# A change to a kernel

A Trainium2 kernel in raw Bass. Each change is traced through the code before it is run; then its result is given, and at the end why.

## The inputs

From the reference program:

~~~python
D_MODEL = 1024
BATCH = 1
SEQ = 1024
DEPTH = 1
HEAD_DIM = 64
N_HEADS_SB = 4
N_HEADS_DIL = 4
N_HEADS_FOX = 4
W_SB = N_HEADS_SB * HEAD_DIM
W_DIL = N_HEADS_DIL * HEAD_DIM
W_FOX = N_HEADS_FOX * HEAD_DIM
CONV_WIDTH = D_MODEL - W_SB - W_DIL - W_FOX
N_CONV_GROUPS = 4
CONV_K = 3
DIL_PATTERNS = ((128, 1), (512, 4), (2048, 16))
BLOCK_Q = 128
REL_BUCKETS = 32
REL_MAX_DIST = 2048
D_FF = ((8 * D_MODEL + 3 * 256 - 1) // (3 * 256)) * 256
PROJ_WIDTH = 3 * W_SB + 3 * W_DIL + 3 * W_FOX + 3 * CONV_WIDTH + N_HEADS_FOX
DN_ALPHA = (2 * DEPTH) ** 0.25
DN_BETA = (8 * DEPTH) ** -0.25
LN_EPS = 1e-5
kernel_name = "hybrid_parallel_sb_dilated_fox_shortconv"
_drawn_inputs = setup_inputs
def setup_inputs(seed: int = 0) -> dict:
    key = jax.random.key(seed)
    ks = jax.random.split(key, 13)
    f32 = jnp.float32
    nrm = lambda k, shape, s: jax.random.normal(k, shape, f32) * s
    return {
        "x": jax.random.normal(ks[0], (BATCH, SEQ, D_MODEL), f32),
        "w_in": nrm(ks[1], (DEPTH, D_MODEL, PROJ_WIDTH), D_MODEL ** -0.5),
        "f_bias": 1.0 + nrm(ks[2], (DEPTH, N_HEADS_FOX), 0.1),
        "conv_w": nrm(ks[3], (DEPTH, CONV_K, CONV_WIDTH), CONV_K ** -0.5),
        "w_out": nrm(ks[4], (DEPTH, D_MODEL, D_MODEL), D_MODEL ** -0.5 * DN_BETA),
        "rel_bias": nrm(ks[5], (REL_BUCKETS, N_HEADS_DIL), 0.1),
        "ln1_g": 1.0 + nrm(ks[6], (DEPTH, D_MODEL), 0.02),
        "ln1_b": nrm(ks[7], (DEPTH, D_MODEL), 0.02),
        "w_gate": nrm(ks[8], (DEPTH, D_MODEL, D_FF), D_MODEL ** -0.5),
        "w_up": nrm(ks[9], (DEPTH, D_MODEL, D_FF), D_MODEL ** -0.5),
        "w_down": nrm(ks[10], (DEPTH, D_FF, D_MODEL), D_FF ** -0.5 * DN_BETA),
        "ln2_g": 1.0 + nrm(ks[11], (DEPTH, D_MODEL), 0.02),
        "ln2_b": nrm(ks[12], (DEPTH, D_MODEL), 0.02),
    }
def setup_inputs(seed=0):
    import zlib
    import numpy as np
    out = dict(_drawn_inputs(seed))
    spreads = {}
    factors = {'f_bias': 53.888, 'rel_bias': 8.0, 'ln1_b': 2.751, 'ln2_g': 8.015, 'ln2_b': 8.174}
    for name, (base, spread) in spreads.items():
        noise = np.random.default_rng([zlib.crc32(name.encode()), seed]).standard_normal(out[name].shape)
        drawn = base * np.exp(spread * noise) if base else spread * noise
        out[name] = __import__('jax').numpy.asarray(drawn.astype(out[name].dtype))
    for name, factor in factors.items():
        out[name] = (out[name] * factor).astype(out[name].dtype)
    return out
~~~

## The kernel

This version passes the check below. Parts that the changes do not touch are left out, as marked.

~~~python
from contextlib import ExitStack
import concourse.bass as bass
import numpy as np
from concourse import mybir
F32 = mybir.dt.float32
F32R = mybir.dt.float32r
BF16 = mybir.dt.bfloat16
ACT = mybir.ActivationFunctionType
ALU = mybir.AluOpType
P = 128
S = 1024
D = 1024
KC = D // P
ST = S // P
HALF = 512
HD = 64
SCALE = HD ** -0.5
FF = 2816
FC = FF // P
GROUPS = FC // 2
PAIRED = (GROUPS - 3) // 2
GATES = 4
W_KIND = 3 * 256
CONV0 = 3 * W_KIND
GATE0 = CONV0 + 3 * 256
ALPHA = 2.0 ** 0.25
EPS = 1e-5
MASKED = 1e30
BUCKETS, MAX_DIST = 32, 2048
SB, DIL, FOX = 0, 1, 2
VW = 192
TAB = 1279
TOEP = 1152
def bucket_starts():
    d = np.arange(S)
    exact = BUCKETS // 2
    nf = np.maximum(d, 1).astype(np.float32)
    large = exact + (np.log(nf / np.float32(exact)) / np.float32(np.log(MAX_DIST / exact))
                     * np.float32(BUCKETS - exact)).astype(np.int32)
    b = np.where(d < exact, d, np.minimum(large, BUCKETS - 1))
    return [(int(k), int(np.argmax(b == k))) for k in range(BUCKETS) if (b == k).any()]
def layer(nc, x, w_in, f_bias, conv_w, w_out, rel_bias, ln1_g, ln1_b, w_gate, w_up, w_down,
          ln2_g, ln2_b, out):
    x, out = x[0], out[0]
    w_in, w_out, w_gate, w_up, w_down = w_in[0], w_out[0], w_gate[0], w_up[0], w_down[0]
    qk_scr = nc.dram_tensor("qk_scr", [6, 2, P, 2, S], F32, kind="Internal").ap()
    v_scr = nc.dram_tensor("v_scr", [6, P, 2, ST, VW], F32, kind="Internal").ap()
    tab_scr = nc.dram_tensor("tab_scr", [4, TAB], F32, kind="Internal").ap()
    cum_scr = nc.dram_tensor("cum_scr", [4, S], F32, kind="Internal").ap()
    X_Q = 2 * ST
    KIND_Q = 12
    PROJ_UNITS = 6 * 3
    CONV_ORDER = [("b", 0), ("c", 0), ("b", 1), ("h", 0), ("c", 1), ("h", 1), ("f", 0)]
    CONV_COL = {"b": CONV0, "c": CONV0 + 256, "h": CONV0 + 512}
    STEPS = [(pr, h, g) for pr in range(6) for h in range(2) for g in (0, 2, 1, 3)]
    NS = len(STEPS)
    CUM = [0]
    for _, _, g in STEPS:
        CUM.append(CUM[-1] + g + 1)
    QUANTA = [(s, j) for s in range(NS) for j in range(STEPS[s][2] + 1)]
    TILES = [(s, a) for s in range(2, NS) for a in range(2)]
    def on_dve(s, a):
        return kind(s) == SB and STEPS[s][2] >= 2 and a == 1
    def finished(s, a, dve):
        return sum(on_dve(r, b) == dve for r in range(s + 1) for b in range(2) if (r, b) <= (s, a))
    def start(s, a):
        return CUM[s - 2] + min(a, STEPS[s - 2][2])
    def kind(s):
        return STEPS[s][0] // 2
    def width(s):
        return (2 * STEPS[s][2] + 2) * P
    persistent, early, attn, late = ExitStack(), ExitStack(), ExitStack(), ExitStack()
    with persistent:
        def sb(stack, name, shape, dt=F32):
            return stack.enter_context(nc.sbuf_tensor(name, shape, dt))
        def sem(name):
            return persistent.enter_context(nc.semaphore(name))
        act_hi = sb(persistent, "act_hi", [P, KC, S], F32R)
        act_lo = sb(persistent, "act_lo", [P, KC, S], F32R)
        ident = sb(persistent, "ident", [P, P])
        ident_bf = sb(persistent, "ident_bf", [P, P], BF16)
        eps_t = sb(persistent, "eps_t", [P, 1])
        to_attn = ExitStack()
        q_st, kh_st, kl_st, v_t = [], [], [], []
        def stacks(stack, par):
            for lst, nm in ((q_st, "q_st"), (kh_st, "kh_st"), (kl_st, "kl_st")):
                lst.append([sb(stack, f"{nm}{par}{h}", [P, S], F32R) for h in range(2)])
            v_t.append(sb(stack, f"v_t{par}", [P, 2, ST, VW], F32R))
        stacks(to_attn, 0)
        conv_out = sb(to_attn, "conv_out", [P, 2, S])
        masks = sb(to_attn, "masks", [P, 2, 2, 256], BF16)
        raw = sb(early, "raw", [P, 3, D])
        w_hi = sb(early, "w_hi", [P, 3, D], F32R)
        w_lo = sb(early, "w_lo", [P, 3, D], F32R)
        stg = sb(early, "stg", [P, 4, 2, HALF], F32R)
        stg_v = sb(early, "stg_v", [P, 2, 2, 2, 2, VW], F32R)
        scratch = sb(early, "scratch", [P, 4, D])
        conv_u = sb(early, "conv_u", [P, S + 2])
        gate_f = sb(early, "gate_f", [GATES, S])
        gate_e = sb(early, "gate_e", [GATES, S])
        conv_wt = sb(early, "conv_wt", [P, 3, 2])
        rel_t = sb(early, "rel_t", [4, BUCKETS])
        fb_t = sb(early, "fb_t", [4, 1])
# ... lines 104 to 107 left out
        rest = [sb(attn, f"rest{n}", [P, 2, S]) for n in range(2)]
        pt_hi = sb(attn, "pt_hi", [P, 3, 2, 256], F32R)
        pt_lo = sb(attn, "pt_lo", [P, 3, 2, 256], F32R)
        bias_t = sb(attn, "bias_t", [P, 2, TOEP])
        negmax = sb(attn, "negmax", [P, 8])
        den = sb(attn, "den", [P, 8])
        rden = sb(attn, "rden", [P, 8])
# ... lines 115 to 130 left out
        psA = persistent.enter_context(nc.psum_tensor("psA", [P, 4, HALF], F32))
        psB = persistent.enter_context(nc.psum_tensor("psB", [P, 4, HALF], F32))
# ... lines 133 to 137 left out
        q_done, q_hi, q_lo = sem("q_done"), sem("q_hi"), sem("q_lo")
        stored_qk = [sem(f"stored_qk{i}") for i in range(4)]
        stored_v = [sem(f"stored_v{i}") for i in range(2)]
        gap_zeroed = sem("gap_zeroed")
        tab_ready, tab_stored = sem("tab_ready"), sem("tab_stored")
        conv_done, conv_act, conv_dve = sem("conv_done"), sem("conv_act"), sem("conv_dve")
        conv_ready = sem("conv_ready")
        gate_step = sem("gate_step")
        cum_ready, cum_stored = sem("cum_ready"), sem("cum_stored")
        qkv_loaded = [sem("qkv_loaded0"), sem("qkv_loaded1")]
        bias_loaded = [sem("bias_loaded0"), sem("bias_loaded1")]
        z_ready, z_read_act, z_read_dve = sem("z_ready"), sem("z_read_act"), sem("z_read_dve")
        exp_done, rden_ready, probs_ready = sem("exp_done"), sem("rden_ready"), sem("probs_ready")
        probs_ready_dve = sem("probs_ready_dve")
        rest_scanned = sem("rest_scanned")
        pt_ready, pt_hi_done, pt_lo_done = sem("pt_ready"), sem("pt_hi_done"), sem("pt_lo_done")
        pv_done, o_hi, o_lo = sem("pv_done"), sem("o_hi"), sem("o_lo")
        conv_split = sem("conv_split")
        raw3_loaded = [sem(f"raw3_loaded{i}") for i in range(3)]
        w3hi_ready, w3lo_ready = sem("w3hi_ready"), sem("w3lo_ready")
# ... lines 158 to 166 left out
        def in_unit(col):
            return w_in[:, col].rearrange("(k p) n -> p k n", p=P)
        def as_chunks(slot):
            return slot.rearrange("p (k n) -> p k n", k=KC)
        block = persistent.enter_context(nc.Block())
        @block.sync
        def _(sp):
# ... lines 174 to 180 left out
            QK_COL = [0, 256, 128, 384]
            def load_qk(col, slot):
                sp.dma_start(as_chunks(raw[:, slot, :]), in_unit(col)).then_inc(raw_loaded[slot], 16)
            def load_v(kind_i, half, slot):
                rows = w_in[half * HALF:(half + 1) * HALF, bass.ds(kind_i * W_KIND + 512, 256)]
                sp.dma_start(raw[:, slot, :].rearrange("p (k n) -> p k n", k=4),
                             rows.rearrange("(k p) n -> p k n", p=P)).then_inc(raw_loaded[slot], 16)
# ... lines 188 to 197 left out
            with sp.Fori(0, 3) as i:
                for c in range(6):
# ... lines 200 to 215 left out
                    elif c == 5:
                        for v in range(4):
                            sp.wait_ge(q_lo, 12 * i + (X_Q + 8 + v + 1))
                            for pr in range(2):
                                sp.dma_start(
                                    v_scr[bass.ds(2 * i + pr, 1), :, :, 2 * v:2 * v + 2, :]
                                    .rearrange("a p t s n -> (a p) t (s n)"),
                                    stg_v[:, v % 2, :, pr, :, :].rearrange("p t s n -> p t (s n)").bitcast(F32))\
                                  .then_inc(stored_v[v % 2], 16)
            for c in range(3, 7):
                u = PROJ_UNITS + c
# ... lines 227 to 242 left out
            def load_pair(pr):
                par = pr % 2
                for h in range(2):
                    for which, part, stride, dst in ((0, 0, S, q_st), (1, 0, 0, kh_st), (1, 1, 0, kl_st)):
                        at = ((pr * 2 + which) * P + h * HD) * 2 * S + part * S
                        sp.dma_start(dst[par][h][:, :].bitcast(F32),
                                     bass.AP(qk_scr.tensor, at, [[stride, 2], [2 * S, HD], [1, S]]))\
                          .then_inc(qkv_loaded[par], 16)
                sp.dma_start(v_t[par][:, :, :, :].bitcast(F32), v_scr[pr]).then_inc(qkv_loaded[par], 16)
            def load_bias(hd):
                if hd < 8:
                    src = bass.AP(tab_scr.tensor, (hd - 4) * TAB, [[1, P], [1, TOEP]])
                    dst = bias_t[:, hd % 2, :]
                else:
                    src = bass.AP(cum_scr.tensor, (hd - 8) * S, [[0, P], [1, S]])
                    dst = bias_t[:, hd % 2, 0:S]
                sp.dma_start(dst, src).then_inc(bias_loaded[hd % 2], 16)
            load_pair(0)
            sp.wait_ge(tab_stored, 16)
            sp.wait_ge(cum_ready, 1)
            sp.dma_start(cum_scr, gate_e[:, :]).then_inc(cum_stored, 16)
            sp.wait_ge(cum_stored, 16)
            sp.wait_ge(conv_ready, 4)
# ... lines 266 to 268 left out
            for pr in range(2, 6):
                sp.wait_ge(pv_done, CUM[8 * (pr - 1)])
                load_pair(pr)
                for hd in (2 * pr, 2 * pr + 1) if pr > 2 else ():
                    sp.wait_ge(z_read_dve, 8 * (hd - 2 - 4) + 8)
                    load_bias(hd)
            sp.wait_ge(pv_done, CUM[8 * 5])
            def slot_free(u):
                if isinstance(u, int) and u < 3:
                    return
                sp.wait_ge(w3hi_ready, u - 2)
                sp.wait_ge(w3lo_ready, u - 2)
# ... lines 281 to 295 left out
            def load_gu(u, slot, w, chunk):
                slot_free(u)
                sp.dma_start(as_chunks(raw3[:, slot, :]),
                             w[:, bass.ds(chunk * P, P)].rearrange("(k p) n -> p k n", p=P))\
                  .then_inc(raw3_loaded[slot], 16)
            def load_dn(u, slot, chunk):
                slot_free(u)
                sp.dma_start(raw3[:, slot, :], w_down[bass.ds(chunk * P, P), :])\
                  .then_inc(raw3_loaded[slot], 16)
# ... lines 305 to 307 left out
            def load_group(it, j):
                at = 12 + 6 * j
                load_gu(12 * it + at, at % 3, w_gate, 4 * it + (2 * j + 2))
                load_gu(12 * it + (at + 1), (at + 1) % 3, w_up, 4 * it + (2 * j + 2))
                load_dn(12 * it + (at + 2), (at + 2) % 3, 4 * it + 2 * j)
                load_dn(12 * it + (at + 3), (at + 3) % 3, 4 * it + (2 * j + 1))
                load_gu(12 * it + (at + 4), (at + 4) % 3, w_gate, 4 * it + (2 * j + 3))
                load_gu(12 * it + (at + 5), (at + 5) % 3, w_up, 4 * it + (2 * j + 3))
# ... lines 316 to 337 left out
        def _(pool):
            pool.memset(ident[:, :], 0.0).then_inc(consts_ready, 1)
            pool.wait_ge(consts_ready, 1)
            pool.affine_select(out=ident[:, :], in_=ident[:, :], compare_op=ALU.not_equal, fill=1.0,
                               base=0, pattern=[[-1, P]], channel_multiplier=1).then_inc(consts_ready, 1)
            pool.memset(stg_v[:, :, :, :, :, HD:P].rearrange("p s t r k n -> p (s t r k) n").bitcast(F32),
                        0.0).then_inc(gap_zeroed, 1)
            pool.memset(conv_u[:, 0:2], 0.0).then_inc(gap_zeroed, 1)
            pool.memset(eps_t[:, :], EPS).then_inc(gap_zeroed, 1)
            pool.wait_ge(consts_ready, 2)
            pool.tensor_copy(ident_bf[:, :], ident[:, :]).then_inc(consts_ready, 1)
            pool.memset(masks[:, :, :, :].rearrange("p a b n -> p (a b n)"), 0.0).then_inc(consts_ready, 1)
            pool.wait_ge(consts_ready, 4)
            for strict in range(2):
                for a in range(2):
# ... lines 353 to 356 left out
            def split_lo(u, slot, n_loaded):
                pool.wait_ge(raw_loaded[slot], n_loaded)
                pool.wait_ge(whi_ready, u + 1)
                pool.tensor_tensor(w_lo[:, slot, :], raw[:, slot, :], w_hi[:, slot, :].bitcast(F32),
                                   ALU.subtract).then_inc(wlo_ready, 1)
            with pool.Fori(0, 3) as i:
                for c in range(6):
# ... lines 364 to 367 left out
            for ch in range(2):
                pool.wait_ge(q_hi, X_Q + 3 * KIND_Q + ch + 1)
                pool.tensor_tensor(act_lo[:, 6 + ch, :], conv_out[:, ch, :],
                                   act_hi[:, 6 + ch, :].bitcast(F32), ALU.subtract).then_inc(conv_split, 1)
            def probabilities(s, a):
                t, W = 2 * s + a, width(s)
                p = probs[s % 3][:, a, 0:W]
                if kind(s) == SB:
                    pool.wait_ge(rest_scanned, t + 1)
                    pool.tensor_tensor(p[:, 0:W - 1], p[:, 0:W - 1], rest[s % 2][:, a, 1:W], ALU.mult)\
                        .then_inc(probs_ready, 1)
                else:
                    pool.wait_ge(rden_ready, t - 32 + 1)
                    pool.tensor_tensor(p, p, rden[:, t % 8:t % 8 + 1].broadcast_to([P, W]), ALU.mult)\
                        .then_inc(probs_ready, 1)
            def split3_lo(u, slot, n_loaded):
                pool.wait_ge(raw3_loaded[slot % 3], n_loaded)
                pool.wait_ge(w3hi_ready, u + 1)
                pool.tensor_tensor(w3_lo[:, slot, :], raw3[:, slot % 3, :], w3_hi[:, slot, :].bitcast(F32),
                                   ALU.subtract).then_inc(w3lo_ready, 1)
            for s in range(NS):
                for a in range(2):
                    if not on_dve(s, a):
                        probabilities(s, a)
            for u in range(12):
                split3_lo(u, u % 6, 16 * (u // 3 + 1))
            with pool.Fori(0, PAIRED) as it:
                for c in range(12):
# ... lines 396 to 399 left out
        def _(act):
            def split_hi(slot, n_loaded):
                act.wait_ge(raw_loaded[slot], n_loaded)
                act.activation(w_hi[:, slot, :], raw[:, slot, :], ACT.Copy).then_inc(whi_ready, 1)
            for Q in range(X_Q):
                st, h = divmod(Q, 2)
# ... lines 406 to 410 left out
                   .then_inc(q_hi, 1)
            for c in (1, 2):
                split_hi(c, 16)
            act.wait_ge(gap_zeroed, 1)
            with act.Fori(0, 3) as i:
                for c in range(6):
                    if c < 4:
                        for n in range(2):
                            Q = 2 * c + n
# ... lines 420 to 424 left out
                    elif c == 5:
                        for v in range(4):
                            act.wait_ge(q_done, 12 * i + (X_Q + 8 + v + 1))
                            if v >= 2:
                                act.wait_ge(stored_v[v % 2], 64 * i + 32)
                            for pr in range(2):
                                op = act.activation(
                                    stg_v[:, v % 2, 0, pr, :, :]
                                    .rearrange("p s (w n) -> p s w n", n=HD)[:, :, 0:3:2, :],
                                    psA[:, v, :].rearrange("p (s r w n) -> p s r w n", s=2, r=2, w=2)
                                    [:, :, pr, :, :], ACT.Copy)
                            op.then_inc(q_hi, 1)
# ... lines 437 to 443 left out
            for c, (what, ch) in enumerate(CONV_ORDER):
                for n in range(2):
# ... lines 446 to 455 left out
                    act.activation(conv_b[:, ch, cols] if what == "b" else conv_c[:, cols], bank,
                                   ACT.Copy).then_inc(conv_act, 1)
                if c + 3 < len(CONV_ORDER):
                    u = PROJ_UNITS + c + 3
# ... lines 460 to 462 left out
            def softmax_part(s, a):
                t, W = 2 * s + a, width(s)
                p = probs[s % 3][:, a, 0:W]
                if kind(s) == SB:
                    z = psA[:, 2 * a:2 * a + 2, :].rearrange("p b n -> p (b n)")[:, 0:W]
                    if s >= 3:
                        act.wait_ge(pt_ready, CUM[s - 2])
                    elif s == 2:
                        act.wait_ge(conv_split, 2)
                    act.wait_ge(z_ready, t + 1)
                    act.activation(p, z, ACT.Sigmoid, scale=-1.0)
                    if s >= 2:
                        if on_dve(s - 2, a):
                            act.wait_ge(probs_ready_dve, finished(s - 2, a, True))
                        else:
                            act.wait_ge(probs_ready, finished(s - 2, a, False))
                    act.activation(rest[s % 2][:, a, 0:W], z, ACT.Sigmoid).then_inc(z_read_act, 1)
                else:
                    act.wait_ge(z_read_dve, t - 32 + 1)
                    act.activation(p, p, ACT.Exp, bias=negmax[:, t % 8:t % 8 + 1], scale=-1.0,
                                   accum_out=den[:, t % 8:t % 8 + 1]).then_inc(exp_done, 1)
            def transposed_hi(s, j):
                k = CUM[s] + j
                act.wait_ge(pt_ready, k + 1)
                if k >= 3:
                    act.wait_ge(pv_done, k - 2)
                act.activation(pt_hi[:, k % 3, :, :].rearrange("p b n -> p (b n)"), psB[:, k % 2, :],
                               ACT.Copy).then_inc(pt_hi_done, 1)
            def mixed_hi(s):
                pr, h, g = STEPS[s]
                act.wait_ge(pv_done, CUM[s + 1])
                lanes = slice(h * HD, (h + 1) * HD)
                act.activation(act_hi[lanes, pr, g * 256:(g + 1) * 256], psB[lanes, 2 + s % 2, 0:256],
                               ACT.Copy).then_inc(o_hi, 1)
            def split3_hi(slot, n_loaded):
                act.wait_ge(raw3_loaded[slot % 3], n_loaded)
                act.activation(w3_hi[:, slot, :], raw3[:, slot % 3, :], ACT.Copy).then_inc(w3hi_ready, 1)
            for s in range(2):
                for a in range(2):
                    softmax_part(s, a)
                if s == 0:
                    for ch in range(2):
                        act.wait_ge(conv_ready, 2 * ch + 2)
                        act.activation(act_hi[:, 6 + ch, :], conv_out[:, ch, :], ACT.Copy)\
                           .then_inc(q_hi, 1)
            act.activation(gate_e[:, :], gate_f[:, :], ACT.Abs).then_inc(gate_step, 1)
            act.wait_ge(gate_step, 3)
            act.activation(gate_e[:, :], gate_e[:, :], ACT.Exp, scale=-1.0).then_inc(gate_step, 1)
            act.wait_ge(gate_step, 4)
            act.activation(gate_e[:, :], gate_e[:, :], ACT.Ln, bias=1.0).then_inc(gate_step, 1)
            for k, (s, j) in enumerate(QUANTA):
                transposed_hi(s, j)
                for r, a in TILES:
                    if start(r, a) + (0 if kind(r) == SB else 1) == k:
                        softmax_part(r, a)
                for r in range(NS):
                    if CUM[r + 1] + 1 == k:
                        mixed_hi(r)
                if CUM[NS - 2] <= k < CUM[NS - 2] + 3:
                    split3_hi(k - CUM[NS - 2], 16)
            mixed_hi(NS - 1)
            def split3(u):
                if u >= 6:
                    act.wait_ge(wo_done, ST if u < 10 else 2 * ST)
                split3_hi(u % 6, 16 * (u // 3 + 1))
            def ln_root(n, st):
                act.wait_ge(ln_stats, n + 1)
                act.activation(std[:, st % 2, 0:1], mv[:, st % 2, 1:2], ACT.Sqrt, bias=eps_t[:, 0:1])\
                   .then_inc(ln_std, 1)
            def x1_hi_part(st):
                for h in range(2):
                    q = 2 * st + h
                    act.wait_ge(x1_t, q + 1)
                    act.activation(act_hi[:, 4 * h:4 * h + 4, st * P:(st + 1) * P],
                                   psB[:, q % 4, :].rearrange("p (k n) -> p k n", k=4), ACT.Copy)\
                       .then_inc(x1_hi, 1)
                act.activation(y[:, st, :], y[:, st, :], ACT.Copy, scale=ALPHA).then_inc(x1_scaled, 1)
            for u in range(3, 10):
                split3(u)
# ... lines 542 to 546 left out
            for u in range(10, 14):
                split3(u)
            def gated_unit(n_gu, par, ch):
                for n in range(2):
                    act.wait_ge(gu_done, n_gu + n + 1)
                    act.activation(silu_t[:, n, :], psA[:, 2 * n, :], ACT.Silu).then_inc(silu_done, 1)
                for n in range(2):
                    act.wait_ge(h_done, n_gu + n + 1)
                    act.activation(h_hi[:, par, ch, n * HALF:(n + 1) * HALF], h_t[:, n, :], ACT.Copy)\
                       .then_inc(hhi_done, 1)
            gated_unit(0, 0, 0)
            gated_unit(2, 0, 1)
            def group(it, j):
                for m in range(3):
                    for c in range(2):
                        u = 12 + 6 * j + 2 * m + 2 + c
                        split3_hi(u % 6, 64 * it + 16 * (u // 3 + 1))
                    if m != 1:
                        gated_unit(8 * it + (4 + 4 * j + m), (j + 1) % 2, m // 2)
# ... lines 566 to 576 left out
        def _(dve):
            chained = [0]
            def chain(op):
                chained[0] += 1
                op.then_inc(dve_step, 1)
                dve.wait_ge(dve_step, chained[0])
            for Q in range(X_Q):
# ... lines 584 to 586 left out
                dve.tensor_tensor(act_lo[part], psA[:, Q % 4, :].rearrange("p (k n) -> p k n", k=4),
                                  act_hi[part].bitcast(F32), ALU.subtract).then_inc(q_lo, 1)
            tab = conv_out[0:4].rearrange("p a n -> p (a n)")[:, 0:TAB]
            base = conv_u[0:4, 2:2 + S]
# ... lines 591 to 602 left out
                chain(dve.tensor_scalar(tab[:, lo + TAB - S:hi + 1 + TAB - S:step], base[:, lo:hi + 1:step],
                                        -float(np.log(count)), None, ALU.add))
            dve.memset(base, 0.0).then_inc(tab_ready, 1)
            dve.wait_ge(gap_zeroed, 1)
            with dve.Fori(0, 3) as i:
                for c in range(4):
                    for n in range(2):
                        Q = 2 * c + n
# ... lines 611 to 619 left out
                for v in range(4):
                    dve.wait_ge(q_hi, 12 * i + (X_Q + 8 + v + 1))
                    for pr in range(2):
                        heads = [stg_v[:, v % 2, part, pr, :, :]
                                 .rearrange("p s (w n) -> p s w n", n=HD)[:, :, 0:3:2, :]
                                 for part in range(2)]
                        op = dve.tensor_tensor(
                            heads[1], psA[:, v, :].rearrange("p (s r w n) -> p s r w n", s=2, r=2, w=2)
                            [:, :, pr, :, :], heads[0].bitcast(F32), ALU.subtract)
                    op.then_inc(q_lo, 1)
            dve.wait_ge(tab_stored, 16)
            dve.wait_ge(gap_zeroed, 3)
            n_act = {("c", 0): 2, ("c", 1): 6}
            for c, (what, ch) in enumerate(CONV_ORDER):
                if what != "h":
# ... lines 635 to 652 left out
            def scores_min(s, a):
# ... lines 654 to 664 left out
                dve.wait_ge(z_ready, t + 1)
                dve.wait_ge(pt_ready, CUM[s - 2])
                if g == 0 and a == 0:
                    dve.wait_ge(bias_loaded[hd % 2], 16 * ((hd - 4) // 2 + 1))
# ... lines 669 to 672 left out
            def shares(s, a):
                t, W = 2 * s + a, width(s)
                if kind(s) == SB:
                    r = rest[s % 2][:, a, 0:W]
                    dve.wait_ge(z_read_act, t + 1)
                    dve.tensor_tensor_scan(r[:, ::-1], r[:, ::-1], r[:, ::-1], 1.0, ALU.mult, ALU.bypass)\
                       .then_inc(rest_scanned, 1)
                    if on_dve(s, a):
                        p = probs[s % 3][:, a, 0:W - 1]
                        dve.wait_ge(rest_scanned, t + 1)
                        dve.tensor_tensor(p, p, r[:, 1:W], ALU.mult).then_inc(probs_ready_dve, 1)
                else:
                    c = slice(t % 8, t % 8 + 1)
                    dve.wait_ge(exp_done, t - 32 + 1)
                    dve.reciprocal(rden[:, c], den[:, c]).then_inc(rden_ready, 1)
            def transposed_lo(s, j):
                k = CUM[s] + j
                dve.wait_ge(pt_hi_done, k + 1)
                dve.tensor_tensor(pt_lo[:, k % 3, :, :].rearrange("p b n -> p (b n)"), psB[:, k % 2, :],
                                  pt_hi[:, k % 3, :, :].rearrange("p b n -> p (b n)").bitcast(F32),
                                  ALU.subtract).then_inc(pt_lo_done, 1)
            def mixed_lo(s):
                pr, h, g = STEPS[s]
                dve.wait_ge(o_hi, s + 1)
                lanes = slice(h * HD, (h + 1) * HD)
                dve.tensor_tensor(act_lo[lanes, pr, g * 256:(g + 1) * 256], psB[lanes, 2 + s % 2, 0:256],
                                  act_hi[lanes, pr, g * 256:(g + 1) * 256].bitcast(F32), ALU.subtract)\
                   .then_inc(o_lo, 1)
            for s in range(2):
                for a in range(2):
                    shares(s, a)
# ... lines 704 to 708 left out
            for k, (s, j) in enumerate(QUANTA):
# ... lines 710 to 715 left out
                        shares(r, a)
                for r in range(NS):
                    if CUM[r + 1] + 1 == k:
                        mixed_lo(r)
            mixed_lo(NS - 1)
            ln_chained = [0]
            def ln_chain(op):
                ln_chained[0] += 1
                op.then_inc(ln_step, 1)
                dve.wait_ge(ln_step, ln_chained[0])
            def ln_moments(st):
                for n in range(2):
                    op = dve.bn_stats(stats[:, st % 2, n, :], y[:, st, n * HALF:(n + 1) * HALF])
                ln_chain(op)
                dve.bn_aggr(mv[:, st % 2, :], stats[:, st % 2, :, :]).then_inc(ln_stats, 1)
            def ln_finish(n, st, parts=1):
                dve.wait_ge(ln_std, n + 1)
                dve.wait_ge(ln_stats, n + 1)
                ln_chain(dve.reciprocal(std[:, st % 2, 1:2], std[:, st % 2, 0:1]))
                yt = y[:, st, :]
                ln_chain(dve.scalar_tensor_tensor(out=yt, in0=yt, scalar=mv[:, st % 2, 0:1],
                                                  in1=gb[:, 0, :], op0=ALU.subtract, op1=ALU.mult))
                for part in range(parts):
                    cols = slice(part * D // parts, (part + 1) * D // parts)
                    dve.scalar_tensor_tensor(out=yt[:, cols], in0=yt[:, cols], scalar=std[:, st % 2, 1:2],
                                             in1=gb[:, 1, cols], op0=ALU.mult, op1=ALU.add)\
                       .then_inc(ln_done, 1)
            def x1_lo_part(st):
                for h in range(2):
                    q = 2 * st + h
                    part = (slice(None), slice(4 * h, 4 * h + 4), slice(st * P, (st + 1) * P))
                    dve.wait_ge(x1_hi, q + 1)
                    dve.tensor_tensor(act_lo[part], psB[:, q % 4, :].rearrange("p (k n) -> p k n", k=4),
                                      act_hi[part].bitcast(F32), ALU.subtract).then_inc(psb_drained, 1)
# ... lines 750 to 768 left out
            def gated_unit(n_gu, par, ch):
                for n in range(2):
                    dve.wait_ge(silu_done, n_gu + n + 1)
                    if not (isinstance(n_gu, int) and n_gu == 0):
                        dve.wait_ge(hlo_done, n_gu + (n - 1))
                    dve.tensor_tensor(h_t[:, n, :], psA[:, 2 * n + 1, :], silu_t[:, n, :], ALU.mult)\
                       .then_inc(h_done, 1)
                for n in range(2):
                    cols = slice(n * HALF, (n + 1) * HALF)
                    dve.wait_ge(hhi_done, n_gu + n + 1)
                    dve.tensor_tensor(h_lo[:, par, ch, cols], h_t[:, n, :],
                                      h_hi[:, par, ch, cols].bitcast(F32), ALU.subtract).then_inc(hlo_done, 1)
            def add_down(n_dn, st, nh):
                q = 2 * st + nh
                dve.wait_ge(dn_done, n_dn + q + 1)
                yp = y[:, st, nh * HALF:(nh + 1) * HALF]
                dve.tensor_tensor(yp, yp, psB[:, q % 4, :], ALU.add).then_inc(psb_drained, 1)
# ... lines 786 to 788 left out
            def group(it, j):
                gated_unit(8 * it + (4 + 4 * j), (j + 1) % 2, 0)
                for q in range(16):
                    add_down(32 * it + 16 * j, q // 2, q % 2)
                gated_unit(8 * it + (4 + 4 * j + 2), (j + 1) % 2, 1)
# ... lines 794 to 812 left out
        def _(pe):
            def product(dst, w, v, first, last):
                pe.matmul(dst, w[0], v[0], start=first, stop=False)
                pe.matmul(dst, w[0], v[1], start=False, stop=False)
                return pe.matmul(dst, w[1], v[0], start=False, stop=last)
            def act_cols(k, cols):
                return act_hi[:, k, cols], act_lo[:, k, cols]
# ... lines 820 to 831 left out
            def unit_w(slot):
                return [as_chunks(w[:, slot, :]) for w in (w_hi, w_lo)]
            def feature_major(dst, slot, n):
                w = unit_w(slot)
                for k in range(KC):
                    op = product(dst, (w[0][:, k, :], w[1][:, k, :]),
                                 act_cols(k, slice(n * HALF, (n + 1) * HALF)), k == 0, k == KC - 1)
                return op
            pe.wait_ge(q_lo, X_Q)
            with pe.Fori(0, 3) as i:
                for c in range(4):
                    pe.wait_ge(wlo_ready, 6 * i + (c + 1))
                    for n in range(2):
                        Q = 2 * c + n
# ... lines 846 to 898 left out
            def transposes(s, j):
# ... lines 900 to 905 left out
                for a in range(2):
                    if j == 0:
                        if on_dve(s, a):
                            pe.wait_ge(probs_ready_dve, finished(s, a, True))
                        else:
                            pe.wait_ge(probs_ready, finished(s, a, False))
                    for b in range(2):
                        kb = 2 * j + b
# ... lines 914 to 916 left out
            def values(s, j):
                pr, h, g = STEPS[s]
                k = CUM[s] + j
                if j == 0 and s >= 2:
                    pe.wait_ge(o_lo, s - 1)
                pe.wait_ge(pt_lo_done, k + 1)
                for b in range(2):
                    v = [v_t[pr % 2][:, part, 2 * j + b, h * HD:h * HD + P] for part in range(2)]
                    op = product(psB[:, 2 + s % 2, 0:256], v, (pt_hi[:, k % 3, b, :], pt_lo[:, k % 3, b, :]),
                                 j == 0 and b == 0, j == g and b == 1)
                op.then_inc(pv_done, 1)
            for s in range(2):
                for a in range(2):
# ... lines 930 to 939 left out
            pe.wait_ge(conv_split, 2)
            pe.wait_ge(o_lo, NS)
            pe.wait_ge(z_read_dve, 64)
            def x1_transposes(st):
                pe.wait_ge(ln_done, st + 1)
                for h in range(2):
                    q = 2 * st + h
                    if q >= 4:
                        pe.wait_ge(psb_drained, q - 3)
                    for k in range(4):
                        c = 4 * h + k
                        op = pe.transpose(psB[:, q % 4, k * P:(k + 1) * P], y[:, st, c * P:(c + 1) * P],
                                          ident[:, :])
                    op.then_inc(x1_t, 1)
# ... lines 954 to 969 left out
            def gated_part(slot, n, m):
                w = [as_chunks(t[:, slot + m, :]) for t in (w3_hi, w3_lo)]
                for k in range(KC):
                    op = product(psA[:, 2 * n + m, :], (w[0][:, k, :], w[1][:, k, :]),
                                 act_cols(k, slice(n * HALF, (n + 1) * HALF)), k == 0, k == KC - 1)
                return op
            def gate_up(u, slot, n_gu, halves=range(2)):
                pe.wait_ge(w3lo_ready, u + 2)
                for n in halves:
                    if not (isinstance(n_gu, int) and n_gu == 0):
                        pe.wait_ge(h_done, n_gu + (n - 1))
                    gated_part(slot, n, 0)
                    gated_part(slot, n, 1).then_inc(gu_done, 1)
            def down(u, slot, n_dn, par, n_h):
                pe.wait_ge(w3lo_ready, u + 2)
                pe.wait_ge(hlo_done, n_h)
                for q in range(16):
                    st, nh = divmod(q, 2)
                    pe.wait_ge(psb_drained, n_dn + (X_Q + q - 3))
                    for ch in range(2):
                        w = [t[:, slot + ch, nh * HALF:(nh + 1) * HALF] for t in (w3_hi, w3_lo)]
                        cols = slice(st * P, (st + 1) * P)
                        op = product(psB[:, q % 4, :], (h_hi[:, par, ch, cols], h_lo[:, par, ch, cols]), w,
                                     ch == 0, ch == 1)
                    op.then_inc(dn_done, 1)
# ... lines 995 to 1004 left out
            def group(it, j):
                at = 12 + 6 * j
                gate_up(12 * it + at, 0, 8 * it + (4 + 4 * j))
                down(12 * it + (at + 2), 2, 32 * it + 16 * j, j % 2, 8 * it + (4 + 4 * j))
                gate_up(12 * it + (at + 4), 4, 8 * it + (4 + 4 * j + 2))
# ... lines 1010 to 1015 left out
            def last_down(q, ch):
                st, nh = divmod(q, 2)
                slot, par, c = (4, 5, 0, 1)[ch], 1 - ch // 2, ch % 2
                w = [t[:, slot, nh * HALF:(nh + 1) * HALF] for t in (w3_hi, w3_lo)]
                cols = slice(st * P, (st + 1) * P)
                return product(psB[:, q % 4, :], (h_hi[:, par, c, cols], h_lo[:, par, c, cols]), w,
                               ch == 0, ch == 3)
# ... lines 1023 to 1038 left out
_NAMES = ["x", "w_in", "f_bias", "conv_w", "w_out", "rel_bias", "ln1_g", "ln1_b", "w_gate", "w_up",
          "w_down", "ln2_g", "ln2_b"]
def kernel(**inputs):
# ... lines 1042 to 1047 left out
    for name in _NAMES:
        a = _np.ascontiguousarray(inputs[name])
        arrays[f"in_{name}"] = a
        args.append(nc.dram_tensor(f"in_{name}", a.shape, _mybir.dt.from_np(a.dtype),
                                   kind="ExternalInput").ap())
    args.append(nc.dram_tensor("out_x", (1, S, D), F32, kind="ExternalOutput").ap())
# ... lines 1054 to 1057 left out
~~~

## The check

Each version is built for the chip and then run in the instruction-level simulator with its race detector on. The run must end, and the outputs must be finite and agree with the reference within bounds. A version can fail by a data race, a semaphore race, a deadlock, NaN or inf, wrong values, a read of memory that it has not written, or a refusal by the build. The simulator fills memory that was never written with NaN and refuses most reads of bytes that still belong to an earlier tile.

## Change 1, to the kernel above

~~~diff
--- before.py
+++ after.py
@@ -28,7 +28,7 @@
 MASKED = 1e30
 BUCKETS, MAX_DIST = 32, 2048
 SB, DIL, FOX = 0, 1, 2
-VW = 192
+VW = 4 * HD
 TAB = 1279
 TOEP = 1152
 def bucket_starts():
@@ -44,7 +44,7 @@
     x, out = x[0], out[0]
     w_in, w_out, w_gate, w_up, w_down = w_in[0], w_out[0], w_gate[0], w_up[0], w_down[0]
     qk_scr = nc.dram_tensor("qk_scr", [6, 2, P, 2, S], F32, kind="Internal").ap()
-    v_scr = nc.dram_tensor("v_scr", [6, P, 2, ST, VW], F32, kind="Internal").ap()
+    v_scr = nc.dram_tensor("v_scr", [6, P, ST, VW], F32, kind="Internal").ap()
     tab_scr = nc.dram_tensor("tab_scr", [4, TAB], F32, kind="Internal").ap()
     cum_scr = nc.dram_tensor("cum_scr", [4, S], F32, kind="Internal").ap()
     X_Q = 2 * ST
@@ -85,19 +85,19 @@
         def stacks(stack, par):
             for lst, nm in ((q_st, "q_st"), (kh_st, "kh_st"), (kl_st, "kl_st")):
                 lst.append([sb(stack, f"{nm}{par}{h}", [P, S], F32R) for h in range(2)])
-            v_t.append(sb(stack, f"v_t{par}", [P, 2, ST, VW], F32R))
+            v_t.append(sb(stack, f"v_t{par}", [P, ST, VW], F32R))
         stacks(to_attn, 0)
+        gate_f = sb(to_attn, "gate_f", [GATES, S])
+        gate_e = sb(to_attn, "gate_e", [GATES, S])
         conv_out = sb(to_attn, "conv_out", [P, 2, S])
         masks = sb(to_attn, "masks", [P, 2, 2, 256], BF16)
         raw = sb(early, "raw", [P, 3, D])
         w_hi = sb(early, "w_hi", [P, 3, D], F32R)
         w_lo = sb(early, "w_lo", [P, 3, D], F32R)
         stg = sb(early, "stg", [P, 4, 2, HALF], F32R)
-        stg_v = sb(early, "stg_v", [P, 2, 2, 2, 2, VW], F32R)
+        stg_v = sb(early, "stg_v", [P, 2, 2, 2, VW], F32R)
         scratch = sb(early, "scratch", [P, 4, D])
         conv_u = sb(early, "conv_u", [P, S + 2])
-        gate_f = sb(early, "gate_f", [GATES, S])
-        gate_e = sb(early, "gate_e", [GATES, S])
         conv_wt = sb(early, "conv_wt", [P, 3, 2])
         rel_t = sb(early, "rel_t", [4, BUCKETS])
         fb_t = sb(early, "fb_t", [4, 1])
@@ -108,6 +108,7 @@
         rest = [sb(attn, f"rest{n}", [P, 2, S]) for n in range(2)]
         pt_hi = sb(attn, "pt_hi", [P, 3, 2, 256], F32R)
         pt_lo = sb(attn, "pt_lo", [P, 3, 2, 256], F32R)
+        o_sum = sb(attn, "o_sum", [P, 3, 256])
         bias_t = sb(attn, "bias_t", [P, 2, TOEP])
         negmax = sb(attn, "negmax", [P, 8])
         den = sb(attn, "den", [P, 8])
@@ -138,7 +139,7 @@
         q_done, q_hi, q_lo = sem("q_done"), sem("q_hi"), sem("q_lo")
         stored_qk = [sem(f"stored_qk{i}") for i in range(4)]
         stored_v = [sem(f"stored_v{i}") for i in range(2)]
-        gap_zeroed = sem("gap_zeroed")
+        pads_ready = sem("pads_ready")
         tab_ready, tab_stored = sem("tab_ready"), sem("tab_stored")
         conv_done, conv_act, conv_dve = sem("conv_done"), sem("conv_act"), sem("conv_dve")
         conv_ready = sem("conv_ready")
@@ -151,7 +152,8 @@
         probs_ready_dve = sem("probs_ready_dve")
         rest_scanned = sem("rest_scanned")
         pt_ready, pt_hi_done, pt_lo_done = sem("pt_ready"), sem("pt_hi_done"), sem("pt_lo_done")
-        pv_done, o_hi, o_lo = sem("pv_done"), sem("o_hi"), sem("o_lo")
+        pv_done, o_moved, o_added = sem("pv_done"), sem("o_moved"), sem("o_added")
+        o_hi, o_lo = sem("o_hi"), sem("o_lo")
         conv_split = sem("conv_split")
         raw3_loaded = [sem(f"raw3_loaded{i}") for i in range(3)]
         w3hi_ready, w3lo_ready = sem("w3hi_ready"), sem("w3lo_ready")
@@ -218,9 +220,9 @@
                             sp.wait_ge(q_lo, 12 * i + (X_Q + 8 + v + 1))
                             for pr in range(2):
                                 sp.dma_start(
-                                    v_scr[bass.ds(2 * i + pr, 1), :, :, 2 * v:2 * v + 2, :]
-                                    .rearrange("a p t s n -> (a p) t (s n)"),
-                                    stg_v[:, v % 2, :, pr, :, :].rearrange("p t s n -> p t (s n)").bitcast(F32))\
+                                    v_scr[bass.ds(2 * i + pr, 1), :, 2 * v:2 * v + 2, :]
+                                    .rearrange("a p s n -> (a p) (s n)"),
+                                    stg_v[:, v % 2, pr, :, :].rearrange("p s n -> p (s n)").bitcast(F32))\
                                   .then_inc(stored_v[v % 2], 16)
             for c in range(3, 7):
                 u = PROJ_UNITS + c
@@ -248,7 +250,7 @@
                         sp.dma_start(dst[par][h][:, :].bitcast(F32),
                                      bass.AP(qk_scr.tensor, at, [[stride, 2], [2 * S, HD], [1, S]]))\
                           .then_inc(qkv_loaded[par], 16)
-                sp.dma_start(v_t[par][:, :, :, :].bitcast(F32), v_scr[pr]).then_inc(qkv_loaded[par], 16)
+                sp.dma_start(v_t[par][:, :, :].bitcast(F32), v_scr[pr]).then_inc(qkv_loaded[par], 16)
             def load_bias(hd):
                 if hd < 8:
                     src = bass.AP(tab_scr.tensor, (hd - 4) * TAB, [[1, P], [1, TOEP]])
@@ -340,10 +342,8 @@
             pool.wait_ge(consts_ready, 1)
             pool.affine_select(out=ident[:, :], in_=ident[:, :], compare_op=ALU.not_equal, fill=1.0,
                                base=0, pattern=[[-1, P]], channel_multiplier=1).then_inc(consts_ready, 1)
-            pool.memset(stg_v[:, :, :, :, :, HD:P].rearrange("p s t r k n -> p (s t r k) n").bitcast(F32),
-                        0.0).then_inc(gap_zeroed, 1)
-            pool.memset(conv_u[:, 0:2], 0.0).then_inc(gap_zeroed, 1)
-            pool.memset(eps_t[:, :], EPS).then_inc(gap_zeroed, 1)
+            pool.memset(conv_u[:, 0:2], 0.0).then_inc(pads_ready, 1)
+            pool.memset(eps_t[:, :], EPS).then_inc(pads_ready, 1)
             pool.wait_ge(consts_ready, 2)
             pool.tensor_copy(ident_bf[:, :], ident[:, :]).then_inc(consts_ready, 1)
             pool.memset(masks[:, :, :, :].rearrange("p a b n -> p (a b n)"), 0.0).then_inc(consts_ready, 1)
@@ -380,6 +380,14 @@
                     pool.wait_ge(rden_ready, t - 32 + 1)
                     pool.tensor_tensor(p, p, rden[:, t % 8:t % 8 + 1].broadcast_to([P, W]), ALU.mult)\
                         .then_inc(probs_ready, 1)
+            def mixed_lo(s):
+                pr, h, g = STEPS[s]
+                pool.wait_ge(o_hi, s + 1)
+                lanes = slice(h * HD, (h + 1) * HD)
+                pool.tensor_tensor(act_lo[lanes, pr, g * 256:(g + 1) * 256], o_sum[lanes, s % 3, :],
+                                   act_hi[lanes, pr, g * 256:(g + 1) * 256].bitcast(F32), ALU.subtract)\
+                    .then_inc(o_lo, 1)
+                pool.wait_ge(o_lo, s + 1)
             def split3_lo(u, slot, n_loaded):
                 pool.wait_ge(raw3_loaded[slot % 3], n_loaded)
                 pool.wait_ge(w3hi_ready, u + 1)
@@ -389,6 +397,12 @@
                 for a in range(2):
                     if not on_dve(s, a):
                         probabilities(s, a)
+                if s >= 3:
+                    pool.wait_ge(probs_ready, finished(s, 1, False))
+                    mixed_lo(s - 3)
+            pool.wait_ge(probs_ready, finished(NS - 1, 1, False))
+            for s in range(NS - 3, NS):
+                mixed_lo(s)
             for u in range(12):
                 split3_lo(u, u % 6, 16 * (u // 3 + 1))
             with pool.Fori(0, PAIRED) as it:
@@ -411,7 +425,6 @@
                    .then_inc(q_hi, 1)
             for c in (1, 2):
                 split_hi(c, 16)
-            act.wait_ge(gap_zeroed, 1)
             with act.Fori(0, 3) as i:
                 for c in range(6):
                     if c < 4:
@@ -429,8 +442,8 @@
                                 act.wait_ge(stored_v[v % 2], 64 * i + 32)
                             for pr in range(2):
                                 op = act.activation(
-                                    stg_v[:, v % 2, 0, pr, :, :]
-                                    .rearrange("p s (w n) -> p s w n", n=HD)[:, :, 0:3:2, :],
+                                    stg_v[:, v % 2, pr, :, :]
+                                    .rearrange("p s (w n) -> p s w n", n=HD)[:, :, 0:4:3, :],
                                     psA[:, v, :].rearrange("p (s r w n) -> p s r w n", s=2, r=2, w=2)
                                     [:, :, pr, :, :], ACT.Copy)
                             op.then_inc(q_hi, 1)
@@ -488,12 +501,19 @@
                     act.wait_ge(pv_done, k - 2)
                 act.activation(pt_hi[:, k % 3, :, :].rearrange("p b n -> p (b n)"), psB[:, k % 2, :],
                                ACT.Copy).then_inc(pt_hi_done, 1)
+            def mixed_move(s):
+                _, h, _ = STEPS[s]
+                act.wait_ge(pv_done, CUM[s + 1])
+                if s >= 3:
+                    act.wait_ge(o_lo, s - 2)
+                act.activation(o_sum[h * HD:(h + 1) * HD, s % 3, :],
+                               psB[(1 - h) * HD:(2 - h) * HD, 2 + s % 2, 0:256], ACT.Copy).then_inc(o_moved, 1)
             def mixed_hi(s):
                 pr, h, g = STEPS[s]
-                act.wait_ge(pv_done, CUM[s + 1])
+                act.wait_ge(o_added, s + 1)
                 lanes = slice(h * HD, (h + 1) * HD)
-                act.activation(act_hi[lanes, pr, g * 256:(g + 1) * 256], psB[lanes, 2 + s % 2, 0:256],
-                               ACT.Copy).then_inc(o_hi, 1)
+                act.activation(act_hi[lanes, pr, g * 256:(g + 1) * 256], o_sum[lanes, s % 3, :], ACT.Copy)\
+                   .then_inc(o_hi, 1)
             def split3_hi(slot, n_loaded):
                 act.wait_ge(raw3_loaded[slot % 3], n_loaded)
                 act.activation(w3_hi[:, slot, :], raw3[:, slot % 3, :], ACT.Copy).then_inc(w3hi_ready, 1)
@@ -516,10 +536,14 @@
                     if start(r, a) + (0 if kind(r) == SB else 1) == k:
                         softmax_part(r, a)
                 for r in range(NS):
+                    if CUM[r + 1] + 2 == k:
+                        mixed_hi(r)
                     if CUM[r + 1] + 1 == k:
-                        mixed_hi(r)
+                        mixed_move(r)
                 if CUM[NS - 2] <= k < CUM[NS - 2] + 3:
                     split3_hi(k - CUM[NS - 2], 16)
+            mixed_hi(NS - 2)
+            mixed_move(NS - 1)
             mixed_hi(NS - 1)
             def split3(u):
                 if u >= 6:
@@ -603,7 +627,6 @@
                 chain(dve.tensor_scalar(tab[:, lo + TAB - S:hi + 1 + TAB - S:step], base[:, lo:hi + 1:step],
                                         -float(np.log(count)), None, ALU.add))
             dve.memset(base, 0.0).then_inc(tab_ready, 1)
-            dve.wait_ge(gap_zeroed, 1)
             with dve.Fori(0, 3) as i:
                 for c in range(4):
                     for n in range(2):
@@ -620,15 +643,13 @@
                 for v in range(4):
                     dve.wait_ge(q_hi, 12 * i + (X_Q + 8 + v + 1))
                     for pr in range(2):
-                        heads = [stg_v[:, v % 2, part, pr, :, :]
-                                 .rearrange("p s (w n) -> p s w n", n=HD)[:, :, 0:3:2, :]
-                                 for part in range(2)]
+                        parts = stg_v[:, v % 2, pr, :, :].rearrange("p s (w n) -> p s w n", n=HD)
                         op = dve.tensor_tensor(
-                            heads[1], psA[:, v, :].rearrange("p (s r w n) -> p s r w n", s=2, r=2, w=2)
-                            [:, :, pr, :, :], heads[0].bitcast(F32), ALU.subtract)
+                            parts[:, :, 1:3, :], psA[:, v, :].rearrange("p (s r w n) -> p s r w n", s=2, r=2, w=2)
+                            [:, :, pr, :, :], parts[:, :, 0:4:3, :].bitcast(F32), ALU.subtract)
                     op.then_inc(q_lo, 1)
             dve.wait_ge(tab_stored, 16)
-            dve.wait_ge(gap_zeroed, 3)
+            dve.wait_ge(pads_ready, 2)
             n_act = {("c", 0): 2, ("c", 1): 6}
             for c, (what, ch) in enumerate(CONV_ORDER):
                 if what != "h":
@@ -691,13 +712,11 @@
                 dve.tensor_tensor(pt_lo[:, k % 3, :, :].rearrange("p b n -> p (b n)"), psB[:, k % 2, :],
                                   pt_hi[:, k % 3, :, :].rearrange("p b n -> p (b n)").bitcast(F32),
                                   ALU.subtract).then_inc(pt_lo_done, 1)
-            def mixed_lo(s):
-                pr, h, g = STEPS[s]
-                dve.wait_ge(o_hi, s + 1)
-                lanes = slice(h * HD, (h + 1) * HD)
-                dve.tensor_tensor(act_lo[lanes, pr, g * 256:(g + 1) * 256], psB[lanes, 2 + s % 2, 0:256],
-                                  act_hi[lanes, pr, g * 256:(g + 1) * 256].bitcast(F32), ALU.subtract)\
-                   .then_inc(o_lo, 1)
+            def mixed_add(s):
+                lanes = slice(STEPS[s][1] * HD, (STEPS[s][1] + 1) * HD)
+                dve.wait_ge(o_moved, s + 1)
+                dve.tensor_tensor(o_sum[lanes, s % 3, :], o_sum[lanes, s % 3, :], psB[lanes, 2 + s % 2, 0:256], ALU.add)\
+                   .then_inc(o_added, 1)
             for s in range(2):
                 for a in range(2):
                     shares(s, a)
@@ -716,8 +735,8 @@
                         shares(r, a)
                 for r in range(NS):
                     if CUM[r + 1] + 1 == k:
-                        mixed_lo(r)
-            mixed_lo(NS - 1)
+                        mixed_add(r)
+            mixed_add(NS - 1)
             ln_chained = [0]
             def ln_chain(op):
                 ln_chained[0] += 1
@@ -918,12 +937,13 @@
                 pr, h, g = STEPS[s]
                 k = CUM[s] + j
                 if j == 0 and s >= 2:
-                    pe.wait_ge(o_lo, s - 1)
+                    pe.wait_ge(o_added, s - 1)
                 pe.wait_ge(pt_lo_done, k + 1)
                 for b in range(2):
-                    v = [v_t[pr % 2][:, part, 2 * j + b, h * HD:h * HD + P] for part in range(2)]
-                    op = product(psB[:, 2 + s % 2, 0:256], v, (pt_hi[:, k % 3, b, :], pt_lo[:, k % 3, b, :]),
-                                 j == 0 and b == 0, j == g and b == 1)
+                    v = v_t[pr % 2][:, 2 * j + b, h * P:(h + 1) * P]
+                    o = psB[:, 2 + s % 2, 0:256]
+                    pe.matmul(o, v, pt_hi[:, k % 3, b, :], start=j == 0 and b == 0, stop=False)
+                    op = pe.matmul(o, v, pt_lo[:, k % 3, b, :], start=False, stop=j == g and b == 1)
                 op.then_inc(pv_done, 1)
             for s in range(2):
                 for a in range(2):
~~~

### Trace

1. The hunks in order:
- `VW` goes from 192 to 256.
- `v_scr`, `v_t` and `stg_v` lose the part dimension.
- `gate_f` and `gate_e` move from `early` to `to_attn`.
- New `o_sum` [P, 3, 256] in `attn`.
- `gap_zeroed` becomes `pads_ready`; `o_moved` and `o_added` are new.
- The V store and load DMAs take the new shapes.
- Pool loses the `stg_v` memset and gains `mixed_lo`.
- ACT loses a wait, writes `stg_v` with `0:4:3`, gains `mixed_move`, and gets a new `mixed_hi` schedule.
- DVE loses a wait, writes the low parts to `1:3`, and trades `mixed_lo` for `mixed_add`.
- PE waits on `o_added` and does two matmuls per block in place of three.

2. V layout. ACT writes 64-column blocks 0 and 3 (high parts of heads 0 and 1). DVE writes blocks 1 and 2 (`parts[:, :, 1:3, :]`). All 256 columns are written, so the removed zeroing leaves no hole. Head 0 takes columns 0:128 = [hi, lo]; head 1 takes 128:256 = [lo, hi]. The operands are partition plus (s, w, n) on both sides, 2 x 2 x 64 elements each. The store moves 2 x 256 floats per partition into `v_scr[..., 2v:2v+2, :]`, and the number of DMAs is unchanged, so `stored_v` and `qkv_loaded` keep their counts.

3. Arithmetic. With `v_t[...][:, 2j+b, h*P:(h+1)*P]` as stationary operand, lanes h*64.. of the bank get hi·(pt_hi+pt_lo) and the other 64 lanes get lo·(pt_hi+pt_lo). `mixed_move` copies the other lanes down or up into `o_sum[lanes]`, and `mixed_add` adds the first lanes. That is the old product plus lo·lo, so the values are right. `mixed_add` has one PSUM input and one SBUF input; the Trainium skill's PSUM page allows a VectorE instruction at most one tensor input from PSUM. Pool's `mixed_lo` reads only SBUF, as it must.

4. The removed waits. `gap_zeroed` had three increments; now `pads_ready` has two, from the memsets of `conv_u` and `eps_t`, and `dve.wait_ge(pads_ready, 2)` meets both. The waits removed from ACT and DVE guarded only the vanished memset.

5. PSUM reuse. Step s writes bank `2 + s % 2` after `o_added >= s-1`, meaning step s-2 was added. That add waited for `o_moved`, so both readers have finished. `o_sum` slot s%3 is rewritten after `o_lo >= s-2`, which counts step s-3. Pool runs `mixed_lo(s-3)` after the probabilities of s. Its wait on `probs_ready` for s is fed by ACT and DVE work scheduled around `start(s, a)`, before quantum CUM[s-1]. `mixed_move(s)` comes at CUM[s+1]+1, later. No cycle appears in the printed lines.

6. Does each `mixed_hi` run once? One group of steps has 1+3+2+4 = 10 quanta, and there are 12 groups, so NS = 48, CUM[48] = 120 and CUM[47] = 116. Step r=0: `mixed_move` at k=2, `mixed_hi` at k=3. Middle step r=23: CUM[24] = 60, move at 61, hi at 62. Step r=46: `CUM[r + 1] + 2` = 118, and k runs to 119, so `mixed_hi(46)` is issued inside the loop. After the loop comes `mixed_hi(NS - 2)`, again step 46. It is issued twice.

7. The consequence. In the loop, step 46 brings `o_hi` to 47. The second copy brings it to 48, before `mixed_move(47)` and `mixed_hi(47)`. Pool's last `mixed_lo(47)` does `pool.wait_ge(o_hi, s + 1)` with 48, so the duplicate meets it. Pool can then read `o_sum[lanes, 2, :]` and `act_hi[lanes, 5, 768:1024]` while ACT has not written them and DVE has not added. In addition, the duplicate rewrites the `act_hi` region of step 46 with nothing ordering it after Pool's `mixed_lo(46)`, which needed only `o_hi >= 47`. Both are unordered accesses on every schedule the semaphores allow. A kernel that gets as far as running has a data race.

8. Moved gates. Left in `early`, `gate_e` could have shared bytes with the new `o_sum`; in `to_attn` both gate tensors stay allocated through attention. So what is live during attention, in bytes per partition? A [4, S] tensor still takes 4096 on every partition.
- persistent: `act_hi` and `act_lo` 65536, `ident` 512, `ident_bf` 256, `eps_t` 32 padded: 66336.
- `to_attn`: six stacks of 4096 = 24576, `v_t0` 8192, gates 8192, `conv_out` 8192, `masks` 2048: 51200.
- the parity 1 stacks that `load_pair` fills: 24576 + 8192 = 32768.
- - `probs`, three of [P, 2, 1024] (widths reach 8·128, used beside `rest` in fp32), if all three are new: 24576.
- `rest` 16384, `pt_hi` and `pt_lo` 12288, `o_sum` 3072, `bias_t` 9216, `negmax`, `den` and `rden` 96 padded.
Sum: 66336 + 51200 + 32768 + 24576 + 16384 + 12288 + 3072 + 9216 + 96 = 215936.

9. The limit. The Trainium skill's SBUF page gives 224 KiB active and about 208 KiB usable after the DMA descriptor scratch, which is 212992. The sum exceeds it by 2944. Does the same count let the earlier version through? It had two `v_t` of 12288 (8192 more), no gates in `to_attn` (8192 less) and no `o_sum` (3072 less): 212864, inside by 128 bytes. So the accounting agrees with the version that passes, and the net growth of 3072 crosses the line. The allocations of `probs` and of the parity 1 stacks are among the lines left out; their sizes are inferred from their printed uses. The construction of `nc` is also left out, so a smaller scratch cannot be excluded.

10. Overlay of early by attention. Under the likely order, everything from the end of `v_t1` keeps its old offset from the base of `to_attn`: the base of `attn` grows by 4096 and `v_t1` shrinks by 4096. Of the rewritten early bytes, `w_lo` slot 2, `stg` and `stg_v` are last used before the `z_ready` chain that precedes the first `probs` write. No separate fault is seen there.

11. Weighing. Two faults stand. The allocation should be met first, while the kernel is being built: 215936 bytes against 212992. If the builder grants more space, the duplicated `mixed_hi(46)` gives a certain data race on `act_hi` and `o_sum`. The forecast is a refusal for lack of SBUF, with the data race as the next candidate; a pass is very unlikely.

Verdict before the run: the build refuses it (chance of passing: 4 in 100).

### Result

The version failed with a data race.

~~~text
RaceCondition: Single-core race (core 0)
WRITE(act_hi) without proper synchronization with prior op READ(act_hi) which is Pool instruction #180, but this WRITE is only synchronized with Pool instructions through #177.
Prior Instruction I-1023 :  PL TensorTensor wait:S[o_hi]>=47 out=[dt.float32r@act_lo_set+529664:[[8192, 64], [1, 256]]] in=[dt.float32@o_sum_set+49408:[[768, 64], [1, 256]], dt.float32@act_hi_set+529664:[[8192, 64], [1, 256]]] op=AluOpType.subtract  update:S[o_lo]++1
Current Instruction I-2244 : ACT Activation wait:S[o_added]>=47 out=[dt.float32r@act_hi_set+529664:[[8192, 64], [1, 256]]] in=[dt.float32@o_sum_set+49408:[[768, 64], [1, 256]], 0, 1, 0] func=ActivationFunctionType.Copy  update:S[o_hi]++1
~~~

## Trying a fix

Steps 6 and 7 found this. The `o_added` wait for 47 marks the second `mixed_hi(46)`; its `act_hi` offset 529664 is 64·8192 + 5·1024 + 256. Pool #180, waiting for `o_hi` 47, is `mixed_lo(46)`; ACT is ordered only through #177. The call after the loop must go.

~~~diff
--- before.py
+++ after.py
@@ -543,5 +543,4 @@
                 if CUM[NS - 2] <= k < CUM[NS - 2] + 3:
                     split3_hi(k - CUM[NS - 2], 16)
-            mixed_hi(NS - 2)
             mixed_move(NS - 1)
             mixed_hi(NS - 1)
~~~

The loop keeps the single `mixed_hi(46)` at k = 118, after its move at 117. Then `mixed_move(47)` and `mixed_hi(47)` follow, so `o_hi` ends at 48 and Pool's last wait is met only by step 47. DVE adds 48 times and Pool subtracts 48 times, which matches PE's `o_lo` wait. The build already accepted the space. What remains is a hidden overlay fault between the shifted attention tensors and the late ones, whose lines are left out. Chance of passing: 84 in 100.

The patched version passed the check.

The run confirms the cure: the single `mixed_hi(46)` at k = 118 suffices, and the feared overlay fault did not show under the check (not run on a chip). No overlap and no part of the change is given up, and no other printed drain call repeats a step. One reading needs care: "marks the second `mixed_hi(46)`" is too strong, since both copies wait for `o_added` 47; only the order after Pool's read points to the second.

## Why change 1 failed

The rule that decides is the one the message states: a write must be synchronized with the earlier read of the same bytes. The latest `o_lo` wait on ACT before the second copy, in `mixed_move(46)`, asks only for 44. Before the change, `mixed_hi(r)` ran at CUM[r + 1] + 1, so the loop's last call was step 46 at k = 117, and only step 47 was left for the drain.

The reported rewrite stores the same values. A chip would still likely be harmed (not run): the extra increment makes `o_hi` 48, so `mixed_lo(47)` may read `o_sum` and `act_hi` before step 47 fills them, and PE's `pe.wait_ge(o_lo, NS)` then accepts a wrong `act_lo`.

The trace in hindsight. The space argument of steps 8 and 9 ended in a false conclusion: step 9's finding that the kernel does not fit. Step 9 set the sum of 215936 bytes against 212992 although it conceded that the allocations of `probs` and of the parity 1 stacks, and the construction of `nc`, were unprinted. It treated an inferred total and an assumed limit as a measurement, and took agreement with the earlier version, 128 bytes inside, as confirmation. Which assumed figure is false is not settled by the printed lines. The failing version was built and ran as far as the race, and the patched version keeps every allocation and passed, so neither exceeds the space that the build grants, and step 11's forecast of a refusal was false.

Steps 6 and 7 had the real fault from printed lines alone. Step 11 should have ranked this traced duplicate above a sum that rested on left-out lines.

Step 5 says the work at `start(s, a)` falls before quantum CUM[s-1]. For DIL and FOX the added 1 can make it equal CUM[s-1]. It is still earlier than `CUM[s+1]+1`, so the conclusion stands.

Step 10 says that everything from the end of `v_t1` keeps its old offset. Under its own order the new `o_sum` comes before `bias_t`, `negmax`, `den` and `rden`, so those move up by 3072 bytes. The patched version has the same allocations and passed, so the check found no fault from it.

To carry over. When a pipelined stage's offset inside a loop changes, compute which last steps the loop still reaches before accepting the drain calls after it: a step issued twice rewrites its output and gives a counting semaphore an increment that later waits take for the next step.
